# A change to a kernel

A Trainium2 kernel in Tile. Each change is traced through the code before it is run; then its result is given, and at the end why.

## The inputs

From the reference program:

~~~python
D_MODEL = 1024
BATCH = 1
SEQ = 256
DEPTH = 2
D_FF = 2752
HEAD_DIM = 64
HEAD_SLOTS = 16
NUM_BUCKETS = 32
T5_MAX_EXACT = 16
T5_MAX_DIST = 128
Q_BLOCK = 128
GATHER_Q_BLOCK = 32
RMS_EPS = 1e-6
NEG_INF = -1e30
MLA_HEADS = 8
MLA_NOPE = 64
MLA_ROPE = 32
MLA_V = 64
MLA_Q_LORA = 256
MLA_KV_LORA = 128
ROPE_THETA = 10000.0
NSA_HEADS = 8
NSA_GROUPS = 2
NSA_HPG = NSA_HEADS // NSA_GROUPS
NSA_CMP_LEN = 32
NSA_CMP_STRIDE = 16
NSA_CMP_HID = 256
NSA_SLC_BLOCK = 64
NSA_SLC_TOP = 8
NSA_WINDOW = 512
NSA_FORCED = 1e6
DIL_PAIRS = ((128, 1), (512, 4), (2048, 16))
DIL_HPG = 4
DIL_SLOTS = len(DIL_PAIRS) * DIL_HPG
MOBA_HEADS = 4
MOBA_BLOCK = 256
MOBA_TOP = 3
EV_SPLITS = (MLA_Q_LORA, MLA_KV_LORA, MLA_ROPE, NSA_HEADS * HEAD_DIM) + (NSA_GROUPS * HEAD_DIM,) * 6 + (3 * NSA_HEADS,)
EV_COLS = sum(EV_SPLITS)
EV_OUT = MLA_HEADS * MLA_V + NSA_HEADS * HEAD_DIM
OD_SPLITS = (DIL_SLOTS * HEAD_DIM,) * 3 + (MOBA_HEADS * HEAD_DIM,) * 3
OD_COLS = sum(OD_SPLITS)
def setup_inputs(seed: int = 0) -> dict:
    key = jax.random.key(seed)
    keys = iter(jax.random.split(key, 32))
    def nrm(shape, scale):
        return jax.random.normal(next(keys), shape, jnp.float32) * scale
    return {
        'x': nrm((BATCH, SEQ, D_MODEL), 1.0),
        'c': nrm((BATCH, D_MODEL), 1.0),
        't5_bias': nrm((NUM_BUCKETS, HEAD_SLOTS), 0.5),
        'ada_w': nrm((DEPTH, D_MODEL, 9 * D_MODEL), D_MODEL ** -0.5),
        'ada_b': nrm((DEPTH, 9 * D_MODEL), 0.02),
        'norm_g': 1.0 + nrm((DEPTH, 3, D_MODEL), 0.05),
        'ffn_w_in': nrm((DEPTH, 2, D_MODEL, 2 * D_FF), D_MODEL ** -0.5),
        'ffn_w_out': nrm((DEPTH, 2, D_FF, D_MODEL), D_FF ** -0.5),
        'ev_w_in': nrm((N_EVEN, D_MODEL, EV_COLS), D_MODEL ** -0.5),
        'ev_w_out': nrm((N_EVEN, EV_OUT, D_MODEL), EV_OUT ** -0.5),
        'mla_q_norm_g': 1.0 + nrm((N_EVEN, MLA_Q_LORA), 0.05),
        'mla_kv_norm_g': 1.0 + nrm((N_EVEN, MLA_KV_LORA), 0.05),
        'mla_w_uq': nrm((N_EVEN, MLA_Q_LORA, MLA_HEADS * (MLA_NOPE + MLA_ROPE)), MLA_Q_LORA ** -0.5),
        'mla_w_ukv': nrm((N_EVEN, MLA_KV_LORA, MLA_HEADS * (MLA_NOPE + MLA_V)), MLA_KV_LORA ** -0.5),
        'mla_qk_g': 1.0 + nrm((N_EVEN, 2, MLA_NOPE + MLA_ROPE), 0.05),
        'nsa_cmp_pe': nrm((N_EVEN, 2, NSA_CMP_LEN, HEAD_DIM), 0.1),
        'nsa_cmp_w1': nrm((N_EVEN, 2, NSA_CMP_LEN * HEAD_DIM, NSA_CMP_HID), (NSA_CMP_LEN * HEAD_DIM) ** -0.5),
        'nsa_cmp_w2': nrm((N_EVEN, 2, NSA_CMP_HID, HEAD_DIM), NSA_CMP_HID ** -0.5),
        'nsa_qk_g': 1.0 + nrm((N_EVEN, 2, HEAD_DIM), 0.05),
        'od_w_in': nrm((N_ODD, D_MODEL, OD_COLS), D_MODEL ** -0.5),
        'od_w_out': nrm((N_ODD, OD_OUT, D_MODEL), OD_OUT ** -0.5),
        'dil_qk_g': 1.0 + nrm((N_ODD, 2, HEAD_DIM), 0.05),
        'moba_qk_g': 1.0 + nrm((N_ODD, 2, HEAD_DIM), 0.05),
    }
def setup_inputs(seed=0):
    import zlib
    import numpy as np
    out = dict(_drawn_inputs(seed))
    spreads = {}
    factors = {'mla_q_norm_g': 8.0,
     'mla_kv_norm_g': 4.141,
     'mla_qk_g': 8.0,
     'nsa_cmp_pe': 4.83,
     'nsa_qk_g': 8.0,
     'dil_qk_g': 8.0,
     'moba_qk_g': 8.0}
    for name, (base, spread) in spreads.items():
        noise = np.random.default_rng([zlib.crc32(name.encode()), seed]).standard_normal(out[name].shape)
        drawn = base * np.exp(spread * noise) if base else spread * noise
        out[name] = jnp.asarray(drawn.astype(out[name].dtype))
    for name, factor in factors.items():
        out[name] = (out[name] * factor).astype(out[name].dtype)
    return out
~~~

## The kernel

This version passes the check below. Parts that the changes do not touch are left out, as marked.

~~~python
import math
from contextlib import ExitStack
import numpy as np
import concourse.bass as bass
import concourse.tile as tile
from concourse import mybir
from concourse._compat import with_exitstack
F32 = mybir.dt.float32
I32 = mybir.dt.int32
F32R = mybir.dt.float32r
AF = mybir.ActivationFunctionType
OP = mybir.AluOpType
AX = mybir.AxisListType
S = 256
# ... lines 15 to 36 left out
):
    nc = tc.nc
    V, A, G, T = nc.vector, nc.scalar, nc.gpsimd, nc.tensor
# ... lines 40 to 42 left out
    slots = ctx.enter_context(tc.tile_pool(name="slots", bufs=NS))
    hl = ctx.enter_context(tc.tile_pool(name="hl", bufs=HLN))
    keep = ctx.enter_context(tc.tile_pool(name="keep", bufs=1))
    small = ctx.enter_context(tc.tile_pool(name="small", bufs=4))
    psum = ctx.enter_context(tc.tile_pool(name="psum", bufs=4, space=bass.MemoryType.PSUM))
    dram = ctx.enter_context(tc.tile_pool(name="dram", bufs=1, space=bass.MemoryType.DRAM))
    ctx.enter_context(tc.manual_schedule())
    def acc():
        return psum.tile([128, 512], F32, tag="acc", name="acc")
    def wps():
        return psum.tile([128, 512], F32, tag="w", name="wps")
    jobs, tiles, done_flags = [], {}, []
# ... lines 55 to 61 left out
    live = []
    def pump():
        while nxt[0] < len(jobs):
# ... lines 65 to 74 left out
            t = slots.tile([128, SLOT], F32, name="slot")
# ... lines 76 to 102 left out
    def settle():
        while owed:
# ... lines 105 to 121 left out
        h = pool.tile([128, width], F32R, tag="H", name="H")
# ... lines 123 to 136 left out
    def piece(i):
        settle()
        while len(ready) <= i:
# ... lines 140 to 142 left out
    def pop(n=1, ahead=True):
# ... lines 144 to 146 left out
        while ahead and prep():
# ... lines 148 to 191 left out
                  lambda v: v.rearrange("p (k s c) -> p k s c", k=2, s=2), 128, 4 * n,
                  (h == 1 or u == 10) and kk + 2 == nk)
    def o_piece(f, u, ft):
        rows = 64 if (u, ft) == (10, 1) else 128
        add_piece(("o", f, u), lambda t: t[0:rows, 1024 * ft:1024 * ft + 1024], ident_dst, rows, 1024, ft == 1)
    def ffn_stream(f, ada, first=None):
        ada = list(ada)
        n = len(ada)
        share = [0, 1, 3, 5, 7, 8, 8] if first else [n * c // 5 for c in range(6)] + [n]
        phase[0] = f
        for c in range(6):
            for kh in range(4 if c < 5 else 2):
                if c == 0 and kh == 2 and first:
                    first()
                ab_job(f, c, kh)
            if c:
                o_job(f, 2 * c - 1)
            o_job(f, 2 * c)
            if f == 0 and c == 2:
                add_job("bias", lambda: write_bias())
            for a in ada[share[c]:share[c + 1]]:
                ada_job(*a)
        for u in range(11):
            if u == 0 and first:
                for uu in range(2):
                    for kp in range(2):
                        u_piece(f, uu, kp)
                for uu in range(2):
                    for kp in range(2, 4):
                        u_piece(f, uu, kp)
            elif not (u == 1 and first):
                for kp in range(4):
                    u_piece(f, u, kp)
            if 0 < u < 9:
                for ft in range(2):
                    o_piece(f, u - 1, ft)
        for u in range(8, 11):
            for ft in range(2):
                o_piece(f, u, ft)
    def norm_ada(n):
        i, b = divmod(n, 3)
        return [(i, 6 * b + s) for s in (0, 2, 1, 3)]
    def gate_ada(n):
        i, b = divmod(n, 3)
        return [(i, 6 * b + s) for s in (4, 5)]
# ... lines 237 to 247 stand in the diff
        m = (800, 920)[h]
        phase[0] = ("ev", -1)[h]
        for kh in range(4):
            add_job(("evi", h, kh), [(
                lambda t, m=m, d=d, n=n: t[:, 0:2 * m].rearrange("p (k c) -> p k c", k=2)[:, :, d:d + n],
                AP(ev_w_in, kh * 256 * 1720 + c, [[1720, 128], [128 * 1720, 2], [1, n]])) for d, c, n in EVC[h]])
            for k in range(2):
                add_piece(("evi", h, kh), lambda t, k=k, m=m: t[:, m * k:m * k + m], ident_dst, 128, m, k == 1)
            if (h, kh) in EVA:
                ada_job(*ev_ada.pop(0))
    add_job(("uq",), [
        (lambda t: t[:, 0:1536].rearrange("p (k c) -> p k c", k=2),
         AP(mla_w_uq, 0, [[768, 128], [128 * 768, 2], [1, 768]]))])
    add_job(("ukv",), [(lambda t: t[:, 0:1024], AP(mla_w_ukv, 0, [[1024, 128], [1, 1024]]))])
    for kv in range(2):
        for z in range(2):
            add_job(("w1", kv, z), [(
                lambda t: t[:, 0:2048].rearrange("p (k c) -> p k c", k=8),
                AP(nsa_cmp_w1, kv * 2048 * 256 + z * 1024 * 256, [[256, 128], [128 * 256, 8], [1, 256]]))])
    for a in ev_ada:
        ada_job(*a)
    for j in range(4):
        add_job(("evo", j), [(
            lambda t: t[:, 0:2048].rearrange("p (k c) -> p k c", k=2),
            AP(ev_w_out, 256 * j * D, [[D, 128], [128 * D, 2], [1, D]]))] if j < 2 else [(
                lambda t, g=g: t[64 * g:64 * g + 64, 0:2048].rearrange("p (k c) -> p k c", k=2),
                AP(ev_w_out, (512 + 256 * g + 128 * (j - 2)) * D, [[D, 64], [64 * D, 2], [1, D]])) for g in range(2)])
        for k in range(2):
            add_piece(("evo", j), lambda t, k=k: t[:, 1024 * k:1024 * k + 1024], ident_dst, 128, 1024, k == 1)
    ffn_stream(1, plan_ada["f1"])
    ffn_stream(2, plan_ada["f2"])
    od_ada = list(plan_ada["od"])
    for q in range(6):
        phase[0] = "od" if q < 2 else -1
        for kh in range(2):
            add_job(("odi", q, kh), [(
                lambda t: t[:, 0:2048].rearrange("p (k c) -> p k c", k=4),
                AP(od_w_in, kh * 512 * 3072 + (0, 1, 2, 4, 5, 3)[q] * 512, [[3072, 128], [128 * 3072, 4], [1, 512]]))])
            if q in (1, 3) and kh == 0:
                ada_job(*od_ada.pop(0))
            for k in range(2):
                add_piece(("odi", q, kh), lambda t, k=k: t[:, 1024 * k:1024 * k + 1024], ident_dst, 128, 1024, k == 1)
    for a in od_ada:
        ada_job(*a)
# ... lines 292 to 297 left out
    ffn_stream(3, plan_ada["f3"])
# ... lines 299 to 369 left out
    def half_mean(v, m):
        V.tensor_scalar(v, v, 0.5 / m, 0.5 * EPS, op0=OP.mult, op1=OP.add)
    modS, modG, gates = {}, {}, {}
    def ada_steps(i, s, factor, eng):
        b, q = divmod(s, 6)
        n = 3 * i + b
        st = []
        first = n == 0 and q in (0, 2)
        def begin():
            st.append(small.tile([128, 512], F32, tag="ada", name="ada", bufs=3))
            if q >= 4:
                G.memset(st[0], 0.0)
                G.dma_start(st[0][0:1, :], AP(ada_b, i * 9 * D + s * 512, [[512, 1], [1, 512]]))
        def part(jh, js):
            if not st:
                begin()
            w = take(("ada", i, s, jh))[:, 0:2048].rearrange("p (j c) -> p j c", j=4)
            c4 = cact[:, 4 * jh:4 * jh + 4]
            a = st[0]
            if eng is V:
                for j in js:
                    if first and j == 3:
                        if jh == 0:
                            st.append(acc())
                        for c in range(4):
                            T.matmul(st[1][:, c:c + 1], lhsT=w[:, 3, 128 * c:128 * c + 128], rhs=c4[:, 3:4],
                                     start=jh == 0 and c == 0, stop=False, skip_group_check=True)
                    elif jh == 0 and j == 0 and q < 4:
                        V.tensor_scalar(a, w[:, j], c4[:, j:j + 1], None, op0=OP.mult)
                    else:
                        V.scalar_tensor_tensor(a, w[:, j], c4[:, j:j + 1], a, op0=OP.mult, op1=OP.add)
            else:
                G.tensor_tensor(w, w, c4[:, :, None].to_broadcast([128, 4, 512]), op=OP.mult)
                G.tensor_tensor(w[:, 0:2], w[:, 0:2], w[:, 2:4], op=OP.add)
                if jh == 0 and q < 4:
                    G.tensor_tensor(a, w[:, 0], w[:, 1], op=OP.add)
                else:
                    G.tensor_tensor(w[:, 0], w[:, 0], w[:, 1], op=OP.add)
                    G.tensor_tensor(a, a, w[:, 0], op=OP.add)
            if js[-1] == 3:
                done(("ada", i, s, jh))
        def finA():
            if q >= 4:
                st.extend(keep.tile([128, 512], F32R, tag="ytmp", name="ahl", bufs=2) for _ in range(2))
                A.activation(st[1], st[0], AF.Copy)
# ... lines 415 to 421 stand in the diff
                for z in range(2):
                    T.matmul(ps, lhsT=onesr, rhs=st[1 + z], start=z == 0, stop=z == 1)
                A.activation(gates[n][:, (q - 4) * 512:(q - 3) * 512], ps, AF.Copy, scale=factor)
                return
            for c in range(4):
                T.matmul(ps[:, c:c + 1], lhsT=st[0][:, 128 * c:128 * c + 128], rhs=ones,
                         start=c == 0 and not first, stop=c == 3, skip_group_check=True)
            bcol = vec[i][:, 4 * s:4 * s + 4]
            c0 = 4 * (q % 2)
            if q < 2:
                if n not in modS:
                    modS[n] = const.tile([128, 8], F32, name=f"modS{n}")
                V.tensor_tensor(modS[n][:, c0:c0 + 4], ps[:, 0:4], bcol, op=OP.add)
            else:
                if n not in modG:
                    modG[n] = const.tile([128, 8], F32, name=f"modG{n}")
                o = modG[n][:, c0:c0 + 4]
                V.scalar_tensor_tensor(o, ps[:, 0:4], 1.0, bcol, op0=OP.add, op1=OP.add)
                V.tensor_tensor(o, o, vec[2][:, 8 * n + c0:8 * n + c0 + 4], op=OP.mult)
# ... lines 441 to 446 stand in the diff
    OF = (7, 8, 9, 10)
    TTJ = 5
    PRE = 1
    OG, FG, RG = 3, 4, 1
    C0, NT = 1, 3
# ... lines 452 to 457 stand in the diff
    def bg_fill(lst, eng=V):
        steps = [(3 * i + s // 6, ada_steps(i, s, 1.0 if (3 * i + s // 6) % 3 == 1 else 0.5, eng)) for i, s in lst]
        for z, (_, (_, parts, fa, fb)) in enumerate(steps):
            nb_ = steps[z + 1][1][0] if z + 1 < len(steps) and lst[z + 1][1] % 6 >= 4 else None
            def last(p=parts[-1][1], fa=fa, fb=fb, nb_=nb_, fbt=FBG if lst[z][1] % 6 >= 4 else FB):
                p()
                if nb_:
                    nb_()
                fins.append((tick[0] + 2, fa))
                fins.append((tick[0] + fbt, fb))
            for nm, p in parts[:-1]:
                bgq.append((index[nm], p))
            bgq.append((index[parts[-1][0]], last))
# ... lines 471 to 477 stand in the diff
        due()
        lim = index[pieces[npre[0]][0]] if npre[0] < len(pieces) else len(jobs)
        while bgq and n > 0 and bgq[0][0] < min(lim, nxt[0]):
            n -= 1
            bgq.pop(0)[1]()
    def bg_next():
        if len(fins) > 1:
            due(True)
        bgq.pop(0)[1]()
    def bg_flush():
        while bgq:
            bg_next()
        due(True)
    def xtile():
        return keep.tile([128, 1152], F32, tag="xn", name="xn", bufs=3)
    def norm_scale(t, v):
        r = small.tile([128, 1], F32, tag="nr", name="nr")
        rsqrt(r, v, 1)
        xn = xtile()[:, 0:D]
        V.tensor_scalar(xn, xs[t], r, None, op0=OP.mult)
        return xn
    def norm_turn(two, bank):
        pss = []
        for t, q, xn in two:
            pss.append(bank())
            for k in range(4):
                T.transpose(pss[-1][:, 128 * k:128 * k + 128], xn[:, (4 * q + k) * 128:(4 * q + k + 1) * 128], ident)
        return pss
    def norm_T(n, two, y, pss):
        yH, yL = y
        yts = []
        for z, ((t, q, _), ps) in enumerate(zip(two, pss)):
            yt = keep.tile([128, 4, 128], F32, tag="ytmp", name="ytmp", bufs=2)
            for k in range(4):
                kk = 4 * q + k
                src = ps[:, 128 * k:128 * k + 128]
                g, sh = modG[n][:, kk:kk + 1], modS[n][:, kk:kk + 1]
                if z == 0:
                    V.tensor_scalar(yt[:, k], src, g, sh, op0=OP.mult, op1=OP.add)
                else:
                    A.activation(yt[:, k], src, AF.Identity, bias=sh, scale=g)
            yts.append(yt)
        for yt, (t, q, _) in zip(yts, two):
            qs, tsl = slice(4 * q, 4 * q + 4), slice(128 * t, 128 * t + 128)
            A.activation(yH[:, t, qs], yt, AF.Copy)
# ... lines 523 to 547 left out
    class Block:
# ... lines 549 to 561 left out
        def tr(self, t, bank=wps):
# ... lines 563 to 567 left out
            norm_T(self.n + 1, two, self.y, norm_turn(two, bank))
# ... lines 569 to 585 left out
    def ffn(f, blk, ada, begin=None):
        n = (0, 2, 3, 5)[f]
        if not begin:
            bg_fill(ada)
        with (es0 if f == 0 else ExitStack()) as es:
# ... lines 591 to 594 left out
            if not begin:
                more()
            fp = fp0 if f == 0 else es.enter_context(tc.tile_pool(name=f"ffn{f}", bufs=2))
            st = {}
            o = None
            def mmU(ab, t, kp, m, h, l):
                yH, yL = blk.y
                for kk in range(2):
                    k = 2 * kp + kk
                    tsl = slice(128 * t, 128 * t + 128)
                    sl = slice(kk * 2 * m, (kk + 1) * 2 * m)
                    mm3(ab[:, 0:2 * m], yH[:, t, k], yL[:, t, k], h[:, sl], l[:, sl], k == 0, k == 7)
            def silu(u, ab, m, ts=(0, 1)):
                for t in ts:
                    s = fp.tile([128, 256], F32, tag="s", name="s", bufs=2)
                    A.activation(s[:, 0:m], ab[t][:, 0:m], AF.Silu)
                    gt = fp.tile([128, 256], F32, tag="g", name="g", bufs=4)
                    V.tensor_tensor(gt[:, 0:m], s[:, 0:m], ab[t][:, m:2 * m], op=OP.mult)
                    st[u, t] = gt
            def TT(u, ts, bank=wps):
                m = 256 if u < 10 else 192
                if ts[0] == 0:
                    st[u, "T"] = fp.tile([128, 2, 2, S], F32R, tag="gT", name="gT", bufs=3)
                gT = st[u, "T"]
                ps = bank()
                for ft in range(2):
                    mm = min(128, m - 128 * ft)
                    for t in ts:
                        T.transpose(ps[0:mm, 256 * ft + 128 * t:256 * ft + 128 * t + 128],
                                    st[u, t][:, 128 * ft:128 * ft + mm], ident)
                tsl = slice(128 * ts[0], 128 * ts[-1] + 128)
                if m == 256:
                    split_evac((gT[:, 0, :, tsl], gT[:, 1, :, tsl]),
                               ps.rearrange("p (f c) -> p f c", f=2)[:, :, tsl])
                else:
                    for ft, mm in ((0, 128), (1, 64)):
                        split_evac((gT[0:mm, 0, ft, tsl], gT[0:mm, 1, ft, tsl]),
                                   ps[0:mm, 256 * ft + 128 * ts[0]:256 * ft + 128 * ts[-1] + 128])
            def O(u, t, ft, h, l, qs=(0, 1)):
                mm = 64 if (u, ft) == (10, 1) else 128
                gT = st[u, "T"]
                tsl = slice(128 * t, 128 * t + 128)
                for q in qs:
                    sl = slice(512 * q, 512 * q + 512)
                    mm3(o[t][q], gT[0:mm, 0, ft, tsl], gT[0:mm, 1, ft, tsl], h[0:mm, sl], l[0:mm, sl],
                        u == 0 and ft == 0, u == 10 and ft == 1)
# ... lines 641 to 648 stand in the diff
                late_setup()
            else:
                abs_ = [[wps(), wps()] for _ in range(2)]
                blk.res(1, AHF)
                for j in range(HLN + XN):
                    mmU(abs_[j // 4][0], 0, j % 4, 256, *piece(j))
                    if j == TRF:
                        piece(HLN + XN - 1)
                        blk.tr(1, acc)
                silu(0, abs_[0], 256, (0,))
                for j in range(HLN + XN):
                    mmU(abs_[j // 4][1], 1, j % 4, 256, *piece(0))
                    pop()
                    if j == 3:
                        silu(0, abs_[0], 256, (1,))
                    if j == TTJ:
                        TT(0, (0, 1), acc)
                for j in range(HLN + XN, 8):
                    for t in range(2):
                        mmU(abs_[1][t], t, j % 4, 256, *piece(0))
                    step()
                silu(1, abs_[1], 256)
            o = [[acc(), acc()] for _ in range(2)]
            if begin:
                TT(0, (0, 1))
            for ft in range(2):
                for t in range(2):
                    O(0, t, ft, *piece(0))
                step()
            for u in range(2, 11):
                m = 256 if u < 10 else 192
                ab = [wps(), wps()]
                for kp in range(4):
                    for t in range(2):
                        mmU(ab[t], t, kp, m, *piece(0))
                    if kp == 0:
                        TT(u - 1, (0, 1))
                    step()
                silu(u, ab, m)
                if u == 10:
                    bg_flush()
                    break
                if begin and u == 8:
                    setup_cm.__exit__(None, None, None)
                    more()
# ... lines 694 to 726 left out
    def attention(ap, units, stile, lag, fill=lambda i: None):
        n = len(units)
        nbmax = max(len(u["br"]) for u in units)
        st = {}
        def s0(i):
            u = units[i]
            st[i] = []
            for qT, kT, _, _ in u["br"]:
                ps = wps()
                T.matmul(ps[:, 0:128], lhsT=qT[:, 0:128], rhs=kT[:, 0:128], start=True, stop=True)
                T.matmul(ps[:, 128:384], lhsT=qT[:, 128:256], rhs=kT[:, 0:256], start=True, stop=True)
                st[i].append(ps)
        def logits(i):
# ... lines 740 to 742 left out
            for b, (_, _, M, _) in enumerate(u["br"]):
                ps = st[i][b]
# ... lines 745 to 752 left out
            st[i] = (s, nm)
        def exps(i):
            s, nm = st[i]
# ... lines 756 to 760 left out
            st[i] = (s, den)
        def scale(i):
            u = units[i]
            nb = len(u["br"])
            p, den = st[i]
# ... lines 766 to 778 left out
        def turns(i):
            p, _ = st[i]
            pss = []
            for b in range(len(units[i]["br"])):
                ps = acc()
# ... lines 784 to 786 left out
            st[i] = pss
        def out_of(i):
            pt = ap.tile([128, nbmax, 384], F32, tag="PT", name="PT", bufs=2)
            for b, ps in enumerate(st[i]):
# ... lines 791 to 794 left out
            st[i] = pt
        def s3(i):
            pair = [(units[j], st.pop(j), j % 2) for j in (i - 1, i)]
            o = acc()
            first = True
            if "extra" in units[i]:
                units[i]["extra"](o)
                first = False
            for b in range(nbmax):
                for z in range(2):
                    for u, pt, hp in pair:
# ... lines 806 to 809 left out
                        T.matmul(o[64 * hp:64 * hp + 64, 128 * z:256], lhsT=v[z], rhs=pt[:, b, 256 * z:256 + 128 * z],
                                 start=first and b == 0 and z == 0, stop=b == nb - 1 and z == 1,
                                 skip_group_check=True)
            st["o"] = (units[i]["dst"], o)
        def s4():
            if "o" in st:
                d, o = st.pop("o")
# ... lines 817 to 842 left out
    def out_proj(oT, nj, n):
        o = [[acc(), acc()] for _ in range(2)]
# ... lines 845 to 852 left out
            for t in range(2):
                mm(t, j, *piece(0))
            pop()
        for t in range(2):
            for j in range(HLN - 1):
                split[0] = G if t and j < OG else V
                mm(t, nj - HLN + j, *piece(0 if t else j))
                if t:
                    pop()
            for q in range(2):
                mm(t, nj - 1, *piece(0 if t else HLN - 1), qr=(q,))
            split[0] = V
            if t:
                blk.tr(0)
                pop()
            else:
                blk.res(0)
        return blk
    def load_bias(dst, b0, eng):
        for a in range(0, 128, NCOPY):
            eng.dma_start(dst[a:a + NCOPY], AP(scr, b0 * NCOPY * 384 + 127 - a,
                                             [[383, NCOPY], [NCOPY * 384, dst.shape[1]], [1, 256]]))
    def even(blk, ada):
        bg_fill(ada)
        pa = [[acc(), acc()] for _ in range(2)]
        pb = []
        def mm(a, h, t, k, ph, pl):
            yH, yL = blk.y
            tsl = slice(128 * t, 128 * t + 128)
            for z, (d, _, n) in enumerate(EVC[h]):
                mm3(a[t][z][:, 0:n], yH[:, t, k], yL[:, t, k], ph[:, d:d + n], pl[:, d:d + n], k == 0, k == 7)
        def proj1(k0, k1):
            for k in range(k0, k1):
                for t in range(2):
                    mm(pb, 1, t, k, *piece(0))
                pop()
                bg(PB[k])
        with tc.tile_pool(name="hlev", bufs=4) as ph:
            open_extra(ph, 4, ("ev",), 800)
            blk.res(1, AHE)
            for k in range(8):
                mm(pa, 0, 0, k, *piece(k))
                if k == TRE:
                    piece(7)
                    blk.tr(1)
# ... lines 898 to 903 stand in the diff
            vml = [ep.tile([128, 8, 64], F32, name=f"vml{t}") for t in range(2)]
            qT = ep.tile([128, 4, S], F32, name="qTn")
            kT = ep.tile([128, 2, S], F32, name="kTn")
            gt = ep.tile([128, 2, 24], F32, name="gt")
            VB = ep.tile([128, 4, 2, 64], F32, name="VB")
            PcT = ep.tile([128, S], F32, name="PcT")
            hT = ep.tile([128, 128], F32, name="hT")
            cc = ep.tile([30, 2, 64], F32, name="cc")
            kcT = ep.tile([128, 2, 16], F32, name="kcT")
            Pc = ep.tile([128, 16, 16], F32, name="Pc")
            w2 = ep.tile([128, 2, 2, 64], F32, name="w2")
            G.dma_start(w2, AP(nsa_cmp_w2, 0, [[64, 128], [256 * 64, 2], [128 * 64, 2], [1, 64]]))
            G.memset(kcT, 0.0)
            G.memset(Pc, 0.0)
            e1_cm = tc.tile_pool(name="ev1", bufs=1)
            e1 = e1_cm.__enter__()
            rtab = e1.tile([128, 2, 2, 2, 32], F32, name="rtab")
            for t in range(2):
                for q in range(2):
                    G.tensor_tensor(rtab[:, t, q, 0, :], rope[:, t, 0:32], ropeg[:, q, :], op=OP.mult)
                    G.tensor_tensor(rtab[:, t, q, 1, 0:16], rope[:, t, 32:48], ropeg[:, q, 16:32], op=OP.mult)
                    G.tensor_tensor(rtab[:, t, q, 1, 16:32], rope[:, t, 48:64], ropeg[:, q, 0:16], op=OP.mult)
            def rot(dst, src, nh, tab):
                t1 = e1.tile([128, 8, 32], F32, name="rot1", tag="rot1")
                t2 = e1.tile([128, 8, 32], F32, name="rot2", tag="rot2")
                G.tensor_tensor(t1[:, 0:nh], src, tab[:, None, 0, :].to_broadcast([128, nh, 32]), op=OP.mult)
                G.tensor_tensor(t2[:, 0:nh, 0:16], src[:, :, 16:32],
                                tab[:, None, 1, 0:16].to_broadcast([128, nh, 16]), op=OP.mult)
                G.tensor_tensor(t2[:, 0:nh, 16:32], src[:, :, 0:16],
# ... lines 933 to 938 stand in the diff
            kn = [ep.tile([128, 2, 128], F32, name=f"kn{t}") for t in range(2)]
            qn = ep.tile([128, 2, 4, 2, 64], F32, name="qn")
            jk = xtile()
            ss = small.tile([128, 2, 3], F32, tag="mss", name="mss")
            rr = small.tile([128, 2, 3], F32, tag="mrr", name="mrr")
            for t in range(2):
                for q, (c0, c1, m) in enumerate(c32):
                    A.activation(jk[:, 0:c1 - c0], pa[t][0][:, c0:c1], AF.Square, accum_out=ss[:, t, q:q + 1])
            kcd = xtile()[:, 0:1024].rearrange("p (t a b c) -> p t a b c", t=2, a=4, b=2)
            for t in range(2):
                A.activation(kcd[:, t], pa[t][1][:, 0:256].rearrange("p (a c) -> p a c", a=4)[:, :, None, :]
                             .to_broadcast([128, 4, 2, 64]), AF.Copy)
            for q, (_, _, m) in enumerate(c32):
                half_mean(ss[:, :, q], m)
            rsqrt(rr.rearrange("p a b -> p (a b)"), ss.rearrange("p a b -> p (a b)"), 6)
            for t in range(2):
                V.tensor_copy(kn[t][:, 0], pa[t][1][:, 256:384])
                for q, (c0, c1, _) in enumerate(c32):
                    V.tensor_scalar(cqn[t][:, c0:c1], pa[t][0][:, c0:c1], rr[:, t, q:q + 1], None, op0=OP.mult)
# ... lines 958 to 963 stand in the diff
                ps = acc()
                for t in range(2):
                    T.transpose(ps[:, 128 * t:128 * t + 128], cqn[t][:, 128 * q:128 * q + 128], ident)
                scaled_evac(cT[:, q, :], ps[:, 0:256], vcol(32 + q))
            T4 = keep.tile([128, 4, S], F32, tag="gate", name="T4", bufs=1)
            for t in range(2):
                ps = acc()
                for a in range(4):
                    T.transpose(ps[:, 128 * a:128 * a + 128], kcd[:, t, a].rearrange("p a c -> p (a c)"), ident)
                pv = ps.rearrange("p (a c) -> p a c", a=4)
                V.tensor_copy(T4[0:64, :, 128 * t:128 * t + 128], pv[0:64])
                if t == 0:
                    V.tensor_copy(T4[64:128, :, 0:127], pv[64:128, :, 1:128])
                else:
                    V.tensor_copy(T4[64:128, :, 127:255], pv[64:128])
            AA = xtile()[:, 0:1024].rearrange("p (v i a) -> p v i a", v=2, i=16)
            G.memset(AA[:, :, :, 30:32], 0.0)
            for kv in range(2):
                pe = vec[3][:, 16 * kv:16 * kv + 16]
                for g in range(2):
                    src = T4[:, 2 * kv + g, :].rearrange("p (n r) -> p r n", r=16)
                    for z in range(2):
                        G.tensor_tensor(AA[:, kv, 8 * z:8 * z + 8, 15 * g:15 * g + 15],
                                        src[:, 0:16:2, z:z + 15],
                                        pe[:, 8 * z:8 * z + 8, None].to_broadcast([128, 8, 15]), op=OP.add)
            proj1(4, 6)
            wuq = take(("uq",))[:, 0:1536].rearrange("p (k c) -> p k c", k=2)
            qps = [[acc(), acc()] for _ in range(2)]
            for t in range(2):
                for z, (c0, c1) in enumerate(((0, 480), (480, 768))):
                    for k in range(2):
                        T.matmul(qps[t][z][:, 0:c1 - c0], lhsT=cT[:, k, 128 * t:128 * t + 128],
                                 rhs=wuq[:, k, c0:c1], start=k == 0, stop=k == 1)
            done(("uq",))
            hsp = ((0, 5), (5, 8))
            ssq = small.tile([128, 2, 16], F32, tag="ssq", name="ssq")
            rq = small.tile([128, 2, 16], F32, tag="rq", name="rq")
            for t in range(2):
                jk = xtile()
                for z, (h0, h1) in enumerate(hsp):
                    A.activation(jk[:, h0 * 96:h1 * 96], qps[t][z][:, 0:(h1 - h0) * 96], AF.Square)
                jq = jk[:, 0:768].rearrange("p (h c) -> p h c", c=96)
                V.tensor_reduce(ssq[:, t, 0:8], jq[:, :, 0:64], axis=AX.X, op=OP.add)
                V.tensor_reduce(ssq[:, t, 8:16], jq[:, :, 64:96], axis=AX.X, op=OP.add)
            half_mean(ssq[:, :, 0:8], 64)
# ... lines 1009 to 1025 left out
            kps = [[acc(), acc()] for _ in range(2)]
# ... lines 1027 to 1051 left out
            ph = acc()
# ... lines 1053 to 1065 left out
            def turn(src, dst, sc, t):
                for hh in range(2):
                    ps = acc()
# ... lines 1069 to 1094 left out
            with tc.tile_pool(name="ev2", bufs=1) as e2:
# ... lines 1096 to 1106 left out
                def nsaT(t):
                    tsl = slice(128 * t, 128 * t + 128)
                    ps = acc()
# ... lines 1110 to 1112 left out
                    ps = acc()
# ... lines 1114 to 1116 left out
                def fold():
                    hold["p"] = acc()
# ... lines 1119 to 1128 left out
                def c1():
                    hv = hT.rearrange("p (v k c) -> p v k c", v=2, k=2)
                    pc = hold["p"] = acc()
# ... lines 1132 to 1137 left out
                def c2():
                    ps = hold["p"] = acc()
                    T.matmul(ps[:, 0:64], lhsT=cp[0:30, CP_SEL:CP_SEL + 128], rhs=cc[:, 1], start=True, stop=True)
                    half_mean(sk, 64)
                    rsqrt(rk, sk, 1)
                    V.tensor_scalar(kcn, cc[:, 0:1, :].to_broadcast([30, 2, 64]), rk, None, op0=OP.mult)
                    A.activation(vrep, ps[:, 0:64], AF.Copy)
                def c3():
                    ps = hold["p"] = acc()
                    T.transpose(ps[:, 0:30], kcn.rearrange("p a c -> p (a c)"), ident[0:30, 0:30])
                    for g in range(2):
                        gs = slice(64 * g, 64 * g + 64)
                        V.tensor_scalar(kcT[gs, g, 0:15], ps[gs, 15 * g:15 * g + 15], gk["n"][gs], None, op0=OP.mult)
                def c4():
                    V.tensor_tensor(VB.rearrange("p a g c -> p (a g) c"), vrep[:, None, :].to_broadcast([128, 8, 64]),
                                    cp[:, CP_HM:CP_HM + 8, None].to_broadcast([128, 8, 64]), op=OP.mult)
                    ps = hold["p"] = acc()
                    psv = ps[:, 0:256].rearrange("q (t h n) -> q t h n", t=2, h=8)
                    for t in range(2):
                        for p in range(4):
                            T.matmul(psv[:, t, 2 * p:2 * p + 2, :], lhsT=qT[:, p, 128 * t:128 * t + 128], rhs=kcT,
                                     start=True, stop=True)
                def c5():
                    psv = hold["p"][:, 0:256].rearrange("q (a n) -> q a n", n=16)
                    V.tensor_tensor(Sc, psv[:, :, 0:15], bias_c.rearrange("q t h n -> q (t h) n"), op=OP.add)
                    V.tensor_reduce(cm, Sc, axis=AX.X, op=OP.max)
                    V.tensor_tensor(Sc, Sc, cm[:, :, None].to_broadcast([128, 16, 15]), op=OP.subtract)
                    A.activation(Sc, Sc, AF.Exp)
                def c6():
                    S4 = Sc.rearrange("q (t h) n -> q t h n", t=2)
                    V.tensor_tensor(S4, S4, mc01[:, :, None, :].to_broadcast([128, 2, 8, 15]), op=OP.mult)
                    V.tensor_reduce(cd, Sc, axis=AX.X, op=OP.add)
                    V.tensor_scalar(cd, cd, 1e-30, None, op0=OP.max)
                    V.reciprocal(cd, cd)
                    c4d = cd.rearrange("q (t p g) -> q t p g", t=2, g=2)
                    V.tensor_tensor(c4d, c4d, gt.rearrange("q t (g p b) -> q t p g b", g=2, p=4)[:, :, :, :, 0], op=OP.mult)
                    V.tensor_tensor(Pc[:, :, 0:15], Sc, cd[:, :, None].to_broadcast([128, 16, 15]), op=OP.mult)
                def c7():
                    ps = hold["p"] = acc()
                    for t in range(2):
                        T.transpose(ps[:, 128 * t:128 * t + 128],
                                    Pc[:, 8 * t:8 * t + 8, :].rearrange("q h n -> q (h n)"), ident)
                def c8():
                    V.tensor_copy(PcT, hold["p"][:, 0:256])
                chain = [c0, c1, c2, c3, c4, c5, c6, c7, c8]
                def fill(i):
                    if i == C0 - 1:
                        fold()
                    if i in (NT, NT + 1):
# ... lines 1187 to 1192 stand in the diff
                gv = gt.rearrange("q t (h b) -> q h b t", b=3)
                o2 = []
                def dst2(p):
                    if not o2:
                        o2.append(ybuf(1, F32R).rearrange("p (j z c) -> p j z c", j=4, z=2))
                    return o2[0][:, p, 0, :], o2[0][:, p, 1, :]
                def mk2(p, g):
                    h = 4 * g + p
                    def extra_(o_):
                        T.matmul(o_[:, 0:256], lhsT=VB[:, p].rearrange("p g c -> p (g c)"), rhs=PcT, start=True,
                                 stop=False, skip_group_check=True)
                    gs = slice(64 * g, 64 * g + 64)
                    return dict(br=[(qT[gs, p, :], kT[gs, b, :], ba[:, h, :],
                                     [vn[t][:, b, 64 * g:64 * g + 64] for t in range(2)]) for b in range(2)],
                                extra=extra_, gate=gv[:, h, 1:3, :], dst=lambda: dst2(p))
                units = [dict(br=[(qTm[:, h, :], kTm[:, h, :], cmask, [vml[t][:, h, :] for t in range(2)])],
                              dst=(oT[:, h // 2, 0, :], oT[:, h // 2, 1, :])) for h in range(8)]
                sx = [xtile().rearrange("p (b c) -> p b c", b=3) for _ in range(3)]
                free = [(x, b) for x in range(3) for b in range(3)]
                def ring(nb_):
                    got = [free.pop(0) for _ in range(nb_)]
                    free.extend(got)
                    return [sx[x][:, b] for x, b in got]
                attention(e2, units + [mk2(p, g) for p in range(4) for g in range(2)], ring, 2, fill)
                bg_flush()
                return out_proj(lambda j: (oT[:, j, 0], oT[:, j, 1]) if j < 4 else
                                (o2[0][:, j - 4, 0], o2[0][:, j - 4, 1]), 8, 1)
    def odd(blk, ada):
        bg_fill(ada)
        def mm(a, t, kp, h, l):
            yH, yL = blk.y
            tsl = slice(128 * t, 128 * t + 128)
            for kk in range(2):
                k = 2 * kp + kk
                mm3(a[t], yH[:, t, k], yL[:, t, k], h[:, 512 * kk:512 * kk + 512],
                    l[:, 512 * kk:512 * kk + 512], k == 0, k == 7)
        a01 = [[acc(), acc()] for _ in range(2)]
        with tc.tile_pool(name="hlod", bufs=4) as ph:
            open_extra(ph, 4, ("od",))
            blk.res(1, AHO)
            for j in range(8):
                mm(a01[j // 4], 0, j % 4, *piece(j))
                if j == TRO:
                    piece(7)
                    blk.tr(1)
# ... lines 1238 to 1241 left out
        with tc.tile_pool(name="od", bufs=1) as op_:
# ... lines 1243 to 1283 left out
            def proj(c):
                a = [(wps if c == 2 else acc)() for _ in range(2)]
                for kp in range(4):
# ... lines 1287 to 1289 left out
                    if c < 2 + POB:
                        bg(1)
# ... lines 1292 to 1294 left out
            def trans(c):
                for qn, m, h0, kind in nat.pop(c, []):
                    for t in range(2):
                        ps = wps()
# ... lines 1299 to 1311 left out
            with tc.tile_pool(name="od2", bufs=1) as o2:
# ... lines 1313 to 1328 left out
                def fill(i):
                    bg(PO[i])
# ... lines 1331 to 1333 left out
    def transpose_rows(r):
        n = rows[r].shape[0]
        ps = acc()
        T.transpose(ps[:, 0:n], rows[r], ident[0:n, 0:n])
        A.activation(vec[r], ps[:, 0:n], AF.Copy)
    def late_setup():
# ... lines 1340 to 1344 left out
        for k in range(4):
            ps = acc()
# ... lines 1347 to 1352 left out
        ps = acc()
# ... lines 1354 to 1361 left out
    def startup(mmU):
        ab = [[wps(), wps()] for _ in range(2)]
        bg_fill(norm_ada(0))
# ... lines 1365 to 1382 left out
        pss = norm_turn(two[0], acc)
# ... lines 1384 to 1387 left out
        for q in range(2):
            due(True)
            norm_T(0, two[q], blk0.y, pss)
            if q == 0:
                piece(3)
                pss = norm_turn(two[1], acc)
# ... lines 1394 to 1405 left out
    blk = ffn(0, blk0, plan_ada["f0"], begin=startup)
    blk = even(blk, plan_ada["ev"])
    with ExitStack() as es12:
        blk = ffn(1, blk, plan_ada["f1"])
        blk = ffn(2, blk, plan_ada["f2"])
    blk = odd(blk, plan_ada["od"])
    ffn(3, blk, plan_ada["f3"])
# ... lines 1413 to 1451 left out
def kernel(**inputs):
# ... lines 1453 to 1460 left out
    for name, a in every:
        a = _np.ascontiguousarray(a)
        arrays[f"in_{name}_dram"] = a
        args.append(nc.dram_tensor(f"in_{name}_dram", a.shape, _mybir.dt.from_np(a.dtype), kind="ExternalInput").ap())
    for i, (shape, dtype) in enumerate(_OUTS):
        dt = _mybir.dt.from_np(_np.dtype(dtype))
        args.append(nc.dram_tensor(f"out_{i}_dram", shape, dt, kind="ExternalOutput").ap())
# ... lines 1468 to 1471 left out
~~~

## The check

Each version is built for the chip and then run in the instruction-level simulator with its race detector on. The run must end, and the outputs must be finite and agree with the reference within bounds. A version can fail by a data race, a semaphore race, a deadlock, NaN or inf, wrong values, a read of memory that it has not written, or a refusal by the build. The simulator fills memory that was never written with NaN and refuses most reads of bytes that still belong to an earlier tile. Tile gives a tile its slot at its first write; tiles of one tag take their slots in the order in which the code first writes them, while other ready work may be reordered; a deadlock over slots is found when the kernel is built. The race detector takes semaphore waits and drains, with what follows from them, as order. Queue order serves between TensorE's matmuls and transposes, except in the row-tile case below; on another engine it does not order a compute instruction's write after an earlier compute instruction's read, whatever the distance. It also counts as data races, when nothing orders them, two engines on one PSUM bank and 32-partition quadrant, reads included; two matmuls from different row tiles of one tiling mode into one bank and quadrant; and two Pool instructions in which different Q7 cores both read or both write the same 16 partitions, the cores being counted from each operand's start partition. A wait on an engine's compute instruction covers its earlier compute instructions. Most reads of SBUF or PSUM bytes last written under another tensor's name are refused, padding included.

## Change 1, to the kernel above

~~~diff
--- before.py
+++ after.py
@@ -237,11 +237,11 @@
     add_job("x", lambda: [nc.sync.dma_start(xs[t], AP(x_in, t * 128 * D, [[D, 128], [1, D]])) for t in range(2)])
     for a in norm_ada(0)[0:2]:
         ada_job(*a)
-    plan_ada = {"f0": gate_ada(0) + norm_ada(1) + norm_ada(2)[0:2], "ev": gate_ada(1) + norm_ada(2)[2:4],
+    plan_ada = {"f0": gate_ada(0) + norm_ada(1) + norm_ada(2)[0:2], "ev": norm_ada(2)[2:4] + gate_ada(1),
                 "f1": gate_ada(2) + norm_ada(3) + norm_ada(4)[0:2], "f2": norm_ada(4)[2:4] + gate_ada(3) + norm_ada(5),
                 "od": gate_ada(4), "f3": gate_ada(5)}
     ffn_stream(0, plan_ada["f0"], first=lambda: [ada_job(*a) for a in norm_ada(0)[2:4]])
-    EVA = ((0, 2), (1, 0), (1, 2))
+    EVA = ((0, 1), (0, 2), (0, 3), (1, 0), (1, 1), (1, 2), (1, 3))
     EVC = (((0, 0, 416), (416, 928, 384)), ((0, 416, 512), (512, 1312, 408)))
     ev_ada = [(*a, (jh,)) for a in plan_ada["ev"] for jh in range(2)]
     for h in range(2):
@@ -415,7 +415,7 @@
                 owed.append(lambda: V.tensor_tensor(st[2], st[0], st[1].bitcast(F32), op=OP.subtract))
         def finB():
             settle()
-            ps = st[1] if first else (acc if n == 0 and q < 4 else wps)()
+            ps = st[1] if first else bank[0]()
             if q >= 4:
                 if q == 4:
                     gates[n] = keep.tile([128, D], F32, tag="gate", name="gate", bufs=1)
@@ -441,6 +441,7 @@
         cut = ((0, 1), (2, 3)) if eng is V else ((0, 1, 2, 3),)
         return begin, [(("ada", i, s, jh), lambda jh=jh, js=js: part(jh, js)) for jh in range(2) for js in cut], finA, finB
     bgq, fins, tick = [], [], [0]
+    bank = [acc]
     TRE, TRF, TRO = 3, 4, 4
     SPL = (1, 0, 0)
     LB = nc.sync, nc.sync, nc.sync
@@ -452,6 +453,7 @@
     AHE, AHF, AHO = 1, 1, 1
     FB, FBG = 5, 5
     PA = 1, 1, 1, 1, 1, 1, 1, 1, 1, 1, 1, 1, 1, 1, 1, 1, 1, 1, 1, 0
+    PC = 1, 1, 1, 1, 1, 1, 1, 1
     PB = 1, 1, 1, 1, 1, 1, 1, 1
     PO = 1, 1, 1, 1, 1, 1, 1, 1, 1, 1, 1, 0
     POB = 2
@@ -471,7 +473,7 @@
         if steps and lst[0][1] % 6 >= 4:
             steps[0][1][0]()
     def due(force=False):
-        while fins and (force or fins[0][0] <= tick[0]):
+        while fins and bank[0] and (force or fins[0][0] <= tick[0]):
             fins.pop(0)[1]()
     def bg(n=2):
         tick[0] += 1
@@ -641,8 +643,10 @@
             def step():
                 pop()
                 bg(1)
+            bank[0] = acc if begin else wps
             if begin:
                 abs_ = begin(mmU)
+                bank[0] = wps
                 bg_fill(ada)
                 for u in range(2):
                     silu(u, abs_[u], 256)
@@ -898,6 +902,7 @@
             for k in range(8):
                 mm(pa, 0, 1, k, *piece(0))
                 pop()
+                bg(PC[k])
             close_extra()
         with tc.tile_pool(name="ev", bufs=1) as ep:
             vn = [ep.tile([128, 2, 128], F32, name=f"vn{t}") for t in range(2)]
@@ -933,6 +938,7 @@
                                 tab[:, None, 1, 16:32].to_broadcast([128, nh, 16]), op=OP.mult)
                 G.tensor_tensor(dst, t1[:, 0:nh], t2[:, 0:nh], op=OP.add)
             pb.extend([wps(), wps()] for _ in range(2))
+            bank[0] = None
             proj1(0, 2)
             c32 = ((0, 256, 256), (256, 384, 128), (384, 416, 32))
             cqn = [e1.tile([128, 416], F32, name=f"cqn{t}") for t in range(2)]
@@ -958,6 +964,7 @@
             krt = e1.tile([128, 2, 32], F32, name="krt")
             for t in range(2):
                 rot(krt[:, t:t + 1], cqn[t][:, None, 384:416], 1, rtab[:, t, 1])
+            bank[0] = acc
             proj1(2, 4)
             cT = e1.tile([128, 3, S], F32, name="cT")
             for q in range(3):
@@ -1187,6 +1194,7 @@
                         nsaT(i - NT)
                     if C0 <= i < C0 + 9:
                         chain[i - C0]()
+                    bank[0] = wps
                     bg(PA[i])
                     if i >= 13:
                         prep(True)
~~~

### Trace

1. Hunks in order.
 - `plan_ada["ev"]` is reordered: norm pieces (0,13),(0,15) now precede gate pieces (0,10),(0,11).
 - `EVA` grows from 3 to 7 places, so seven of the eight ada half-jobs sit among the `evi` jobs.
 - `finB` takes its PSUM tile from `bank[0]()`.
 - `bank = [acc]` is new, as is `PC`, eight ones.
 - `due` stops when `bank[0]` is None.
 - `ffn` sets `bank[0]` to acc or wps, then wps after `begin`.
 - `even` gets `bg(PC[k])` in the second k loop, `bank[0] = None` before `proj1(0, 2)`, and `bank[0] = acc` before `proj1(2, 4)`.
 - `fill` sets `bank[0] = wps`.
 - Tags touched: "acc" and "w" (4 banks each), "ada" (3), "gate" (1), "ytmp" (2), slots.

2. Job order against consumption order. `ev_ada` is 13/jh0, 13/jh1, 15/jh0, 15/jh1, 10/jh0, 10/jh1, 11/jh0, 11/jh1. `EVA` is visited as (0,1),(0,2),(0,3),(1,0),(1,1),(1,2),(1,3), popping from the front. The eighth goes out through `for a in ev_ada: ada_job(*a)` after w1. `bg_fill` walks the same list, so `bgq` has rising job indices. No name is lost or doubled.

3. Tick table. `bg_flush` at u == 10 of `ffn(0)` empties `bgq` and `fins`. Counting ticks from 1 in `even`, the PC loop gives ticks 1 to 8, `proj1(0,2)` 9 and 10, `proj1(2,4)` 11 and 12, `proj1(4,6)` 13 and 14, the last proj1 call 15 and 16 (its line is not printed), and `fill(0)` 17. Each step has 4 parts and one runs per tick. 13 ends at tick 4 (`finB` due 9), 15 at 8 (due 13), 10 at 12 (`finA` due 14, `finB` 17), and 11 at 16 (`finA` 18, `finB` 21 = `fill(4)`). Under the old order the gate steps ended at ticks 4 and 8 of a count starting in proj1, so their `finB` calls fell at 9 and 13, also `fill(0)` and `fill(4)`. The gate work keeps its place.

4. Is `bank[0]()` ever called on None? `finB` runs only from `fins`, and `fins` is popped only in `due`, which tests `bank[0]` each trip. At ticks 9 and 10 nothing pops. The call cannot happen.

5. Does the tick 11 `finB` (13) find an acc bank? `pa` holds all four acc tiles. Their readers are the Square and Copy activations, the `kn` copies and the `cqn` scalings. All are written before `bank[0] = acc`, so the new tile's first matmul waits only on earlier instructions. Its readers are the V operations inside `finB` itself. The next acc users, `cT`, follow. Tick 13 (15) comes after the `cT` and `T4` evacuations and before `qps`. There is no cycle.

6. Would wps have been wrong there? `pb` takes all four "w" tiles just before `bank[0] = None` and accumulates until k = 7, so a wps in proj1 would wait for ever. In the PC loop bank is still wps, but the earliest `finB` is due at 9, beyond tick 8. A forced `due` in that loop would also find "w" free, as `pb` comes later.

7. "ada" has 3 slots. 13 begins at tick 1 and 15 at tick 5. 10 begins through `nb_` at tick 8 and 11 through `nb_` at tick 12. The fourth tile needs 13's slot, whose last reader is the matmul of tick 11. `due()` stands before the parts in `bg`, so that reader is written first. With late parts, 13's end at t gives `finB` at max(t+5, 11), while 11 begins no earlier than t+8, which is at least 12. The order holds.

8. First write of the gate tiles. `lst[0][1] % 6` is now 1, so `bg_fill` does not begin early. `nb_` at z = 1 sees 10 % 6 = 4 and calls `begin`, which does the memset and then the bias DMA. `part` accumulates only after that. For 13 the first part has jh 0, j 0 and q = 1, so `V.tensor_scalar` writes `a` in full. No read precedes its write.

9. "gate" has one slot, shared by `gates[0]`, `T4` and `gates[1]`. Could `gates[1]` be written before `T4`? It is created in `finB` of q == 4, tick 17 at the earliest in ordinary running, and `T4` is written between ticks 12 and 13. `T4`'s readers are the `AA` additions on G, written before `proj1(4, 6)`. The order stays gates[0], T4, gates[1], with each release ahead.

10. "ytmp". The gate `finA` at tick 14 takes two ahl tiles, as it did at the old tick 6 in the same `proj1(4, 6)`. `blk.tr(1)` used the tag earlier, in the k == TRE trip. The owed subtraction is settled by `settle()` in the next `piece` or in `finB`.

11. Slot flow. The condition is `bgq[0][0] < min(lim, nxt[0])`. Ada halves 1 to 3 lie before `evi(1,0)`, so PC trips 0 to 5 can run. Trips 6 and 7 need both pieces of `evi(1,0)` prepared. By then seven pieces are popped and hl buffers are returning. By tick 14, 14 parts have run, exactly the seven halves ahead of "uq", so `take(("uq",))` is not stuck behind an unread ada slot. NS and the body of `pump` are left out, as are, outside `bg_flush`, the places where `bg_next` is called. If a left-out line forces `bg_next` while bank is None, `due(True)` does nothing. That could press on "ada", but no printed line does it.

12. If parts 6 and 7 of PC slip by two ticks, `finB` of 15 would fall in the last proj1 with acc, near `kps`, whose four banks may be open. The margin is 13 against 15. The order there is not printed.

13. Other phases. In `ffn(0)` the begin phase uses acc and then wps, as the old expression chose for n == 0, q < 4 and for the rest. Later ffns set wps. `odd` inherits wps from `ffn(2)`. `fill` restores wps before `bg`, and `bg_flush` after attention uses it. `modS[2]` and `modG[2]` exist already from `ffn(0)`, and c0 = 4 fills the other half before `out_proj` needs it.

14. PSUM rules. `finB`'s tile has its bank to itself, with start on c == 0 only. The Trainium skill's PSUM page says `first_mm` clears bits over the whole bank and later matmuls onto clear bits overwrite, so the four columns come out right.

15. Weighing. No printed line gives a fault. The riskiest new access is `finB`'s acc tile while proj1 runs; it is closed by `bank[0] = acc` standing after the last reads of `pa`. What remains is a slot deadlock if the unprinted pump delays parts. A pass is expected.

Verdict before the run: it passes the check (chance of passing: 83 in 100).

### Result

The version passed the check.

## Why change 1 passed

A near version deadlocked:

~~~text
DeadlockException: Deadlock detected!
Tile wps_2246 (needed by I-2247, InstMatmult from kernel.py::427) is waiting for a slot of tag 'w' of pool 'psum' (bufs=4); all of that tag's slots are held by wps_2226, wps_2227, wps_2228, wps_2229.
Tile H_2264 (needed by I-2266, InstActivation from kernel.py::125) is waiting for a slot of tag 'H' (without tag= or offset=, a tile's tag is its name) of pool 'hl' (bufs=4); all of that tag's slots are held by H_2112, H_2132, H_2144, H_2242.
[cut]
~~~

From that version to this one:

~~~diff
--- before.py
+++ after.py
@@ -242,5 +242,5 @@
                 "od": gate_ada(4), "f3": gate_ada(5)}
     ffn_stream(0, plan_ada["f0"], first=lambda: [ada_job(*a) for a in norm_ada(0)[2:4]])
-    EVA = ((0, 0), (0, 2), (1, 0), (1, 2))
+    EVA = ((0, 1), (0, 2), (0, 3), (1, 0), (1, 1), (1, 2), (1, 3))
     EVC = (((0, 0, 416), (416, 928, 384)), ((0, 416, 512), (512, 1312, 408)))
     ev_ada = [(*a, (jh,)) for a in plan_ada["ev"] for jh in range(2)]
@@ -416,5 +416,5 @@
         def finB():
             settle()
-            ps = st[1] if first else (acc if n == 0 and q < 4 else wps)()
+            ps = st[1] if first else bank[0]()
             if q >= 4:
                 if q == 4:
@@ -442,4 +442,5 @@
         return begin, [(("ada", i, s, jh), lambda jh=jh, js=js: part(jh, js)) for jh in range(2) for js in cut], finA, finB
     bgq, fins, tick = [], [], [0]
+    bank = [acc]
     TRE, TRF, TRO = 3, 4, 4
     SPL = (1, 0, 0)
@@ -454,5 +455,5 @@
     PA = 1, 1, 1, 1, 1, 1, 1, 1, 1, 1, 1, 1, 1, 1, 1, 1, 1, 1, 1, 0
     PC = 1, 1, 1, 1, 1, 1, 1, 1
-    PB = 0, 0, 0, 0, 1, 1, 1, 1
+    PB = 1, 1, 1, 1, 1, 1, 1, 1
     PO = 1, 1, 1, 1, 1, 1, 1, 1, 1, 1, 1, 0
     POB = 2
@@ -473,5 +474,5 @@
             steps[0][1][0]()
     def due(force=False):
-        while fins and (force or fins[0][0] <= tick[0]):
+        while fins and bank[0] and (force or fins[0][0] <= tick[0]):
             fins.pop(0)[1]()
     def bg(n=2):
@@ -643,6 +644,8 @@
                 pop()
                 bg(1)
+            bank[0] = acc if begin else wps
             if begin:
                 abs_ = begin(mmU)
+                bank[0] = wps
                 bg_fill(ada)
                 for u in range(2):
@@ -936,4 +939,5 @@
                 G.tensor_tensor(dst, t1[:, 0:nh], t2[:, 0:nh], op=OP.add)
             pb.extend([wps(), wps()] for _ in range(2))
+            bank[0] = None
             proj1(0, 2)
             c32 = ((0, 256, 256), (256, 384, 128), (384, 416, 32))
@@ -961,4 +965,5 @@
             for t in range(2):
                 rot(krt[:, t:t + 1], cqn[t][:, None, 384:416], 1, rtab[:, t, 1])
+            bank[0] = acc
             proj1(2, 4)
             cT = e1.tile([128, 3, S], F32, name="cT")
@@ -1190,4 +1195,5 @@
                     if C0 <= i < C0 + 9:
                         chain[i - C0]()
+                    bank[0] = wps
                     bg(PA[i])
                     if i >= 13:
~~~

The weak place is `finB` taking a PSUM bank while `proj1` runs. `pb.extend([wps(), wps()] for _ in range(2))` takes all four "w" tiles, which accumulate until k = 7.

The `PC` trips are ticks 1 to 8. Step (0,13) runs its last part at tick 4, so with `FB` at 5 its `finB` is due at tick 9, the first trip of `proj1(0, 2)`. `bg` calls `due()` whatever its `n` is.

In the near version `finB` there took `wps`. That fits the message: wps_2246 waits while wps_2226 to wps_2229, likely the `pb` tiles, hold tag "w". Their release needs later `proj1` pieces, written behind that matmul; the stuck H_2264 is likely the knock-on.

Here `bank[0] = None` with the test in `due` holds `fins` back through ticks 9 and 10. Acc would not serve yet, since `pa` still holds its four banks. `bank[0] = acc` stands after the last reads of `pa`, so `finB` runs at tick 11 on a bank that earlier instructions free. Step (0,15), due at 13 if its parts do not slip, falls after the `cT` and `T4` evacuations and before `qps`.

The rule comes from the message and the stated slot order: a tile whose tag has no free slot gets one only when an earlier holder of that tag is released. The near version gave no program, so nothing reached a chip.

The trace in hindsight. The forecast was right. Steps 3, 5 and 6 decided it: the due tick of 9, the free acc bank at tick 11, and the statement that a `wps` inside `proj1` would wait for ever, which is the near version's message. Steps 11 and 12 rested on left-out lines: `pump`, `NS`, the last `proj1` call and the order around `kps`. The pass settles that neither the slot flow nor the "ada" slots deadlock at these settings. Whether the two-tick slip of step 12 occurred in this run is not shown.

To carry over. When deferred work that takes a PSUM tile is moved earlier, list the tick at which each piece falls due and check that its tag has a slot whose release is already written at that point. Check also that a call with a zero work count does not still run the deferred part.
